# A change to a kernel

A Trainium2 kernel in raw Bass. Each change is traced through the code before it is run; then its result is given, and at the end why.

## The inputs

From the reference program:

~~~python
D_MODEL = 1024
BATCH = 1
SEQ = 512
DEPTH = 1
DEC_BATCH = 8
DEC_SEQ = 8
PAST_LEN = 4096
PAGE_SIZE = 128
MIX_WIDTH = D_MODEL
POOL_CH = MIX_WIDTH // 2
CONV_CH = MIX_WIDTH - POOL_CH
POOL_WINDOWS = (2, 4, 8, 16)
N_POOL_GROUPS = len(POOL_WINDOWS)
POOL_GROUP = POOL_CH // N_POOL_GROUPS
POOL_BUF = max(POOL_WINDOWS) - 1
CONV_TAPS = 31
CONV_BUF = CONV_TAPS - 1
IN_COLS = POOL_CH + 2 * CONV_CH
N_EXPERTS = 32
TOP_K = 4
D_FF = D_MODEL
SWIGLU_LIMIT = 7.0
SWIGLU_ALPHA = 1.702
MOE_BLOCK = 128
RMS_EPS = 1e-5
LN_EPS = 1e-5
kernel_name = "hymba_pool_conformer_moe_step"
_drawn_inputs = setup_inputs
def setup_inputs(seed: int = 0) -> dict:
    key = jax.random.key(seed)
    ks = jax.random.split(key, 24)
    f = jnp.float32
    nrm = lambda k, shape, s: jax.random.normal(k, shape, f) * s
    return {
        "x_prompt": nrm(ks[0], (BATCH, SEQ, D_MODEL), 1.0),
        "x_sample": nrm(ks[1], (DEC_BATCH, DEC_SEQ, D_MODEL), 1.0),
        "state_pool": nrm(ks[2], (DEPTH, DEC_BATCH, POOL_BUF, POOL_CH), 1.0),
        "state_conv": nrm(ks[3], (DEPTH, DEC_BATCH, CONV_BUF, CONV_CH), 0.5),
        "g_mix": 1.0 + nrm(ks[4], (DEPTH, D_MODEL), 0.1),
        "w_in": nrm(ks[5], (DEPTH, D_MODEL, IN_COLS), D_MODEL ** -0.5),
        "pool_w": nrm(ks[6], (DEPTH, N_POOL_GROUPS, POOL_GROUP, POOL_GROUP), POOL_GROUP ** -0.5),
        "pool_scale": 1.0 + nrm(ks[7], (DEPTH, POOL_CH), 0.1),
        "conv_w": nrm(ks[8], (DEPTH, CONV_TAPS, CONV_CH), CONV_TAPS ** -0.5),
        "conv_b": nrm(ks[9], (DEPTH, CONV_CH), 0.01),
        "conv_ln_g": 1.0 + nrm(ks[10], (DEPTH, CONV_CH), 0.1),
        "conv_ln_b": nrm(ks[11], (DEPTH, CONV_CH), 0.01),
        "w_out": nrm(ks[12], (DEPTH, MIX_WIDTH, D_MODEL), MIX_WIDTH ** -0.5),
        "g_moe": 1.0 + nrm(ks[13], (DEPTH, D_MODEL), 0.1),
        "w_router": nrm(ks[14], (DEPTH, D_MODEL, N_EXPERTS), D_MODEL ** -0.5),
        "b_router": nrm(ks[15], (DEPTH, N_EXPERTS), 0.01),
        "w_gate_up": nrm(ks[16], (DEPTH, N_EXPERTS, D_MODEL, 2 * D_FF), D_MODEL ** -0.5),
        "b_gate_up": nrm(ks[17], (DEPTH, N_EXPERTS, 2 * D_FF), 0.01),
        "w_down": nrm(ks[18], (DEPTH, N_EXPERTS, D_FF, D_MODEL), D_FF ** -0.5),
        "b_down": nrm(ks[19], (DEPTH, N_EXPERTS, D_MODEL), 0.01),
        "g_final": 1.0 + nrm(ks[20], (D_MODEL,), 0.1),
    }
def setup_inputs(seed=0):
    import zlib
    import numpy as np
    out = dict(_drawn_inputs(seed))
    spreads = {}
    factors = {'conv_ln_b': 2.997, 'b_gate_up': 8.0, 'b_down': 8.0, 'b_router': 2.718}
    for name, (base, spread) in spreads.items():
        noise = np.random.default_rng([zlib.crc32(name.encode()), seed]).standard_normal(out[name].shape)
        drawn = base * np.exp(spread * noise) if base else spread * noise
        out[name] = __import__('jax').numpy.asarray(drawn.astype(out[name].dtype))
    for name, factor in factors.items():
        out[name] = (out[name] * factor).astype(out[name].dtype)
    return out
~~~

## The kernel

This version passes the check below. Parts that the changes do not touch are left out, as marked.

~~~python
from contextlib import ExitStack
import concourse.bass as bass
# ... lines 3 to 8 stand in the diff
ALU = mybir.AluOpType
ACT = mybir.ActivationFunctionType
AX = mybir.AxisListType
WINDOWS = (2, 4, 8, 16)
TOP_K = 4
RMS_EPS = 1e-5
LN_EPS = 1e-5
# ... lines 16 to 22 stand in the diff
                    w_gate_up, b_gate_up, w_down, b_down, g_final,
                    y_prompt, y_sample, pool_prompt, conv_prompt, pool_sample, conv_sample,
                    normed_dram, rows_dram):
    _, SEQ, D = x_prompt.shape
    NB, NT, _ = x_sample.shape
    NS = NB * NT
    T = SEQ + NS
    CH = pool_scale.shape[1]
    G = CH // P
    TAPS = conv_w.shape[1]
    PB, CB = state_pool.shape[2], state_conv.shape[2]
    E = w_router.shape[2]
    K = D // P
    FF = w_down.shape[2]
    KF = FF // P
    rows = [P] * (SEQ // P) + [NS]
    J = len(rows)
# ... lines 40 to 49 stand in the diff
            return ctx.enter_context(nc.sbuf_tensor(name, shape, dt))
        def sem(name):
            return ctx.enter_context(nc.semaphore(name))
# ... lines 53 to 90 stand in the diff
        cwT = sb("cwT", [P, G, TAPS])
        ident = sb("ident", [P, P])
        before = sb("before", [P, P], F16)
        ones = sb("ones", [P, P], F16)
# ... lines 95 to 101 stand in the diff
        mv = sb("mv", [P, J, 2])
        st = sb("st", [P, 6])
        lnr = sb("lnr", [P, 2, J])
        fix = sb("fix", [P, PB])
# ... lines 106 to 115 left out
        desti = sb("desti", [P, 3, J, TOP_K], I32)
        dmod = sb("dmod", [P, 2, J, TOP_K])
        nth = sb("nth", [P, TOP_K])
        none = sb("none", [P, COLS])
# ... lines 120 to 145 stand in the diff
        s_proj, s_sig, s_glu, s_u, s_convp, s_convs, s_z, s_pm, s_pool = (
            sem(n) for n in ("s_proj", "s_sig", "s_glu", "s_u", "s_convp", "s_convs", "s_z", "s_pm", "s_pool"))
        s_tail, s_tailev, s_cache, s_lnf, s_var, s_std, s_nrm, s_lnb, s_conv = (
            sem(n) for n in ("s_tail", "s_tailev", "s_cache", "s_lnf", "s_var", "s_std", "s_nrm", "s_lnb", "s_conv"))
# ... lines 150 to 158 stand in the diff
        s_comb, s_ss3, s_rs3, s_fin, s_out = (sem(n) for n in ("s_comb", "s_ss3", "s_rs3", "s_fin", "s_out"))
        s_L = sem("s_L")
        s_hrst = [sem(f"s_hrst{i}") for i in range(2)]
        s_tout = [sem(f"s_tout{i}") for i in range(2)]
        s_newest = sem("s_newest")
        s_row = sem("s_row")
# ... lines 165 to 181 stand in the diff
        def n_loops(eng):
            eng.wait_ge(s_tab, 2)
            return eng.value_load(nit_i[0:1, 1:2], min_val=E // 2 - 1, max_val=(E + MAX_OVER) // 2 - 1)
        def chunk_view(s, a):
            return ring[:, s, :].rearrange("p (a n) -> p a n", a=a)
        @block.sync
        def _(sp):
            for j in range(J):
                src = x_prompt[0, j * P:(j + 1) * P, :] if j < J - 1 else x_sample.rearrange("b t d -> (b t) d")
# ... lines 191 to 218 stand in the diff
            nit = n_loops(sp)
            with sp.Fori(0, nit) as it:
                e = [sp.value_load(blk_i[0:1, bass.ds(2 * it + n, 1)], min_val=0, max_val=E - 1) for n in (1, 2, 3)]
                for u in range(2):
# ... lines 223 to 229 stand in the diff
            for j in range(J):
                if j >= RING // 2:
                    sp.wait_ge(s_comb, TOP_K * (j - RING // 2 + 1))
                sp.dma_start(choices(j), rows_dram[j * P * TOP_K:(j * P + rows[j]) * TOP_K, :].rearrange("(p k) n -> p (k n)", k=TOP_K)
                             ).then_inc(s_gat[j], 16)
        @block.gpsimd
        def _(g):
# ... lines 237 to 256 left out
            def gather(n0, it):
                n = n0 + 2 * it
                b = n0 % 2
                g.wait_ge(s_idx, n + 1)
                if n0 >= 2:
                    g.wait_ge(s_txd, n - 1)
                g.sem_inc(s_issued, 1)
                g.indirect_dma_start(row_buf[b][:, :], None, normed_dram[:, :],
                                     bass.IndirectOffsetOnAxis(ap=idx_cur[b][:, 0:1], axis=0),
                                     bounds_check=T - 1, oob_is_err=False).then_inc(s_xg[b], 16)
            def scatter(i0, it):
                i, b = i0 + 2 * it, i0 % 2
                g.wait_ge(s_row, i + 1)
                g.wait_ge(s_y, i + 1)
                g.sem_inc(s_issued, 1)
                g.indirect_dma_start(rows_dram[:, :], bass.IndirectOffsetOnAxis(ap=row_cur[b][:, 0:1], axis=0),
                                     y_sb[b][:, :], None, bounds_check=TOP_K * T - 1, oob_is_err=False).then_inc(s_yst[b], 16)
            for n, (src, own, ready) in enumerate(((u_s, PB, s_u), (glu_s, CB, s_glu))):
                g.wait_ge(ready, 2 * G)
# ... lines 276 to 289 stand in the diff
            for n, (v, a) in enumerate(((g_mix, 8), (g_moe, 8), (pool_scale, 4), (conv_b, 4), (conv_ln_g, 4), (conv_ln_b, 4))):
                r = (0, 8, 16, 20, 24, 28)[n]
                act.dma_start(vec_rows[r:r + a, :], v[0].rearrange("(k p) -> k p", p=P)).then_inc(s_vec, 16)
            act.dma_start(cw_rows, conv_w[0]).then_inc(s_vec, 16)
            act.dma_start(sp_rows, state_pool[0].rearrange("b r c -> (b r) c")).then_inc(s_vec, 16)
            for a in range(2):
                act.dma_start(sc_rows[:, a, :], state_conv[0, a * NB // 2:(a + 1) * NB // 2].rearrange("b r c -> (b r) c")).then_inc(s_vec, 16)
# ... lines 297 to 304 stand in the diff
                return act.activation(out=s, in_=src, func=ACT.Square, accum_out=out)
# ... lines 306 to 312 stand in the diff
            act.wait_ge(s_rs, 1)
            for j in range(J):
                if j >= 2:
                    act.wait_ge(s_tx, 2 * (j - 1))
                act.activation(out=row_buf[j % 2][0:rows[j], :], in_=h[0:rows[j], j, :], func=ACT.Copy,
                               scale=ss[0:rows[j], 2, j:j + 1]).then_inc(s_xr, 1)
# ... lines 319 to 354 left out
            for j in range(J):
                act.wait_ge(s_lnb, j + 1)
                for c in range(G):
                    act.activation(out=yT[:, G + c, j * P:j * P + rows[j]], in_=ps[:, 4 + j % 2, c * P:c * P + rows[j]],
                                   func=ACT.Silu, scale=lng[:, c:c + 1], bias=lnb[:, c:c + 1]).then_inc(s_conv, 1)
# ... lines 360 to 414 stand in the diff
                               bias=eps[0:r, :]).then_inc(s_ss3, 1)
                act.wait_ge(s_fin, j + 1)
                dst = y_prompt[0, j * P:(j + 1) * P, :] if j < J - 1 else y_sample.rearrange("b t d -> (b t) d")
# ... lines 418 to 420 left out
        def _(dve):
            chain = [0]
            def link(ins):
                chain[0] += 1
                ins.then_inc(s_chain, 1)
                dve.wait_ge(s_chain, chain[0])
# ... lines 427 to 438 left out
            def scaled(out, half, gT, r):
                return dve.tensor_tensor(out, ps[:, half, :].rearrange("p (k t) -> p k t", k=HALF)[:, :, 0:r],
                                         gT[:, HALF * half:HALF * half + HALF].unsqueeze(2).to_broadcast([P, HALF, r]), ALU.mult)
# ... lines 442 to 495 left out
            for j in range(J):
                r, bank = rows[j], (0, 1, 2, 3, 6)[j]
                if j >= 2:
# ... lines 499 to 509 stand in the diff
                dve.tensor_tensor(L[0:r, j, :], ps[0:r, 4, j * E:(j + 1) * E], br[0:r, :], ALU.add).then_inc(s_L, 1)
# ... lines 511 to 514 left out
            for j in range(J):
# ... lines 516 to 528 stand in the diff
            for j in range(J):
                last = dve.tensor_tensor(oh[:, j], iota_s[:, 0:E].unsqueeze(1).to_broadcast([P, TOP_K, E]),
                                         idxf[:, j, :].unsqueeze(2).to_broadcast([P, TOP_K, E]), ALU.is_equal)
# ... lines 532 to 570 left out
            for j in range(J):
# ... lines 572 to 578 left out
                dve.tensor_scalar(inB[:, :, 0, :], inB[:, :, 0, :], tokid[:, j:j + 1], None, ALU.mult).then_inc(s_ab, 1)
            dve.tensor_copy(blk_e[:, 0:E], iota_s[:, 0:E])
            link(dve.tensor_tensor(cmp[:], iota_s[:, 0:COLS - E].unsqueeze(2).to_broadcast([P, COLS - E, E]),
# ... lines 582 to 588 stand in the diff
            dve.tensor_scalar(nit_i[:, 1:2], nit_i[:, 0:1], 1, None, ALU.arith_shift_right).then_inc(s_tab, 1)
            dve.wait_ge(s_inv, J)
            choice = ps[:, 4, J * E + COLS:J * E + 2 * COLS]
# ... lines 592 to 596 left out
            def tokens(i0, it):
                b = i0 % 2
                if i0 >= 2:
                    dve.wait_ge(s_xg[b], 16 * (i0 // 2) + 16 * it)
                dve.tensor_copy(idx_cur[b][:], slot_tok[:, bass.ds(i0 + 2 * it, 1)]).then_inc(s_idx, 1)
            def places(i0, it):
                b = i0 % 2
                if i0 >= 2:
                    dve.wait_ge(s_yst[b], 16 * (i0 // 2) + 16 * it)
# ... lines 606 to 654 stand in the diff
                for k in range(TOP_K):
                    n = j * TOP_K + k
# ... lines 657 to 667 left out
        def _(pe):
# ... lines 669 to 680 left out
            def turn(src, r, first, ready, done):
                for half in range(2):
                    if first is not None:
                        pe.wait_ge(ready, first + half)
                    for m in range(HALF):
                        k = HALF * half + m
                        last = pe.transpose(ps[:, half, m * P:m * P + r], src[0:r, k * P:(k + 1) * P], ident[0:r, 0:r])
                    last.then_inc(done, 1)
            for j in range(J):
                pe.wait_ge(s_xr, j + 1)
# ... lines 691 to 711 stand in the diff
                    last = pe.transpose(ps[0:r, bank, c * P:(c + 1) * P], src(c), ident[:])
                last.then_inc(s_tail, 1)
            tails_of(lambda c: u_p[:, c, PB + SEQ - PB:], PB, 0)
# ... lines 715 to 739 left out
            for j in range(J):
                r = rows[j]
                pe.wait_ge(s_nrm, j + 1)
                if j >= 2:
                    pe.wait_ge(s_conv, G * (j - 1))
# ... lines 745 to 752 stand in the diff
                if j >= 2:
# ... lines 754 to 760 stand in the diff
                r = rows[j]
                pe.wait_ge(s_hr, j + 1)
                turn(row_buf[j % 2], r, 2 * j - 1 if j else None, s_hnT, s_rt)
# ... lines 764 to 766 left out
                for k in range(K):
# ... lines 768 to 777 stand in the diff
            output(1)
            pe.wait_ge(s_conv, G * J)
            for j in range(J):
# ... lines 781 to 790 stand in the diff
                    pe.matmul(ps[:, 5, j * E:(j + 1) * E], lhsT=ones[:], rhs=mask[:, i, :], start=i == 0, stop=False)
                r = rows[j]
                pe.matmul(ps[:, 5, j * E:(j + 1) * E], lhsT=before[0:r, :], rhs=mask[0:r, j, :], start=j == 0, stop=True)
            for j in range(J):
                r = rows[j]
                last = pe.matmul(ps[:, 5, J * E:(J + 1) * E], lhsT=ones[0:r, :], rhs=mask[0:r, j, :], start=j == 0, stop=j == J - 1)
            last.then_inc(s_rank, 1)
            for j in range(J):
                r = rows[j]
                pe.wait_ge(s_ab, j + 1)
                for k in range(TOP_K):
                    last = pe.matmul(ps[:, 4, J * E:J * E + 2 * COLS], lhsT=inA[0:r, k, :], rhs=inB[0:r, k, :, :],
# ... lines 803 to 865 stand in the diff
            turn_x(2, 0)
            down(0, 0)
            turn_h(1, 0)
            nit = n_loops(pe)
            with pe.Fori(0, nit) as it:
                for u in range(2):
                    gate_up(2 + u, it)
# ... lines 873 to 879 stand in the diff
_OUTS = [(1, 512, 1024), (8, 8, 1024), (1, 1, 15, 512), (1, 1, 30, 512), (1, 8, 15, 512), (1, 8, 30, 512)]
# ... lines 881 to 891 left out
    for i, shape in enumerate(_OUTS):
# ... lines 893 to 898 left out
~~~

## The check

Each version is built for the chip and then run in the instruction-level simulator with its race detector on. The run must end, and the outputs must be finite and agree with the reference within bounds. A version can fail by a data race, a semaphore race, a deadlock, NaN or inf, wrong values, a read of memory that it has not written, or a refusal by the build. The simulator fills memory that was never written with NaN and refuses most reads of bytes that still belong to an earlier tile. The race detector takes semaphore waits and drains, with what follows from them, as order. Queue order serves between TensorE's matmuls and transposes, except in the row-tile case below; on another engine it does not order a compute instruction's write after an earlier compute instruction's read, whatever the distance. It also counts as data races, when nothing orders them, two engines on one PSUM bank and 32-partition quadrant, reads included; two matmuls from different row tiles of one tiling mode into one bank and quadrant; and two Pool instructions in which different Q7 cores both read or both write the same 16 partitions, the cores being counted from each operand's start partition. A wait on an engine's compute instruction covers its earlier compute instructions. Most reads of SBUF or PSUM bytes last written under another tensor's name are refused, padding included.

## Change 1, to the kernel above

~~~diff
--- before.py
+++ after.py
@@ -3,6 +3,7 @@
 from concourse import mybir
 P = 128
 F32 = mybir.dt.float32
+F32R = mybir.dt.float32r
 F16 = mybir.dt.float16
 I32 = mybir.dt.int32
 U32 = mybir.dt.uint32
@@ -16,7 +17,7 @@
 NO_ROW = 1 << 16
 LIMIT = 7.0
 ALPHA = 1.702
-RING = 8
+RING = 4
 SLOT = 2048
 def hybrid_moe_step(nc, x_prompt, x_sample, state_pool, state_conv, g_mix, w_in, pool_w, pool_scale,
                     conv_w, conv_b, conv_ln_g, conv_ln_b, w_out, g_moe, w_router, b_router,
@@ -40,10 +41,9 @@
     MAX_OVER = TOP_K * T // P
     COLS = E + MAX_OVER + 2
     GU_CHUNKS, DN_CHUNKS = K, KF // 2
-    IN_CHUNKS, OUT_CHUNKS = 6, K // 2
-    MIX_CHUNKS = IN_CHUNKS + OUT_CHUNKS
+    IN_CHUNKS = 6
     assert D == 1024 and CH == 512 and FF == D and SEQ == 512 and NS == 64
-    assert (2 * (GU_CHUNKS + DN_CHUNKS)) % RING == 0
+    assert GU_CHUNKS % RING == 0 and DN_CHUNKS == RING
     HALF = 4
     with ExitStack() as ctx:
         def sb(name, shape, dt=F32):
@@ -53,38 +53,6 @@
         ring = sb("ring", [P, RING, SLOT])
         h = sb("h", [P, J, D])
         row_buf = [sb(f"row_buf{i}", [P, D]) for i in range(2)]
-        xT = [sb(f"xT{i}", [P, K, P]) for i in range(2)]
-        mixT = sb("mixT", [P, K, T])
-        xnT = mixT
-        yT = mixT
-        u_p = sb("u_p", [P, G, PB + SEQ])
-        u_s = sb("u_s", [P, G, NB, PB + NT])
-        glu_p = sb("glu_p", [P, G, CB + SEQ])
-        glu_s = sb("glu_s", [P, G, NB, CB + NT])
-        shared = sb("shared", [P, 2, G * T])
-        conv = shared[:, 0, :].rearrange("p (c t) -> p c t", c=G)
-        z = shared[:, 1, :].rearrange("p (c t) -> p c t", c=G)
-        flat = shared[:, :, :].rearrange("p a n -> p (a n)")
-        gate_s, up_s, sig_s = (flat[:, n * FF:(n + 1) * FF] for n in range(3))
-        sig_p = [sb(f"sig_p{i}", [P, T]) for i in range(2)]
-        win_p = [sb(f"win_p{i}", [P, PB + SEQ]) for i in range(2)]
-        win_s = [sb(f"win_s{i}", [P, NB, PB + NT]) for i in range(2)]
-        newest = [xT[i][:, 0:2, :].rearrange("p k t -> p (k t)").rearrange("p (c t) -> p c t", c=G) for i in range(2)]
-        spare = mixT[:, :, :].rearrange("p k t -> p (k t)")
-        hT = spare[:, 0:FF].rearrange("p (k t) -> p k t", k=KF)
-        gfin = spare[:, FF:FF + D]
-        oh = spare[:, 2048:2048 + J * TOP_K * E].rearrange("p (j k e) -> p j k e", j=J, k=TOP_K)
-        inA = spare[:, 3840:3840 + TOP_K * P // 2].bitcast(F16).rearrange("p (k s) -> p k s", k=TOP_K)
-        inB = spare[:, 4096:4096 + TOP_K * COLS].bitcast(F16).rearrange("p (k a n) -> p k a n", k=TOP_K, a=2)
-        cmp = spare[:, 3072:3072 + (COLS - E) * E].rearrange("p (n e) -> p n e", e=E)
-        y_sb = [sb(f"y_sb{i}", [P, D]) for i in range(2)]
-        bias = sb("bias", [E, 2 * FF + D])
-        vec_rows = sb("vec_rows", [32, P])
-        cw_rows = y_sb[0][0:TAPS, CH:2 * CH]
-        sp_rows = y_sb[0][0:NB * PB, 0:CH]
-        sc_rows = y_sb[1][0:NB // 2 * CB, :].rearrange("p (a n) -> p a n", a=2)
-        tails = [y_sb[0][:, 512:1024], sb("tail1", [64, CH])]
-        poolw = sb("poolw", [P, G, P])
         router = sb("router", [P, K, E])
         br = sb("br", [P, E])
         vecT = sb("vecT", [P, 32])
@@ -95,7 +63,8 @@
         iota_s = sb("iota_s", [P, P])
         tokid = sb("tokid", [P, J])
         base1 = sb("base1", [P, E])
-        part = sb("part", [P, 1])
+        part = sb("part", [2 * E, 1])
+        low = sb("low", [2 * E, 1])
         inv = sb("inv", [P, PB])
         eps = sb("eps", [P, 1])
         ss = sb("ss", [P, 4, J])
@@ -120,26 +89,74 @@
         tok_f = sb("tok_f", [P, COLS])
         blk_e = sb("blk_e", [P, COLS])
         blk_i = sb("blk_i", [1, COLS], I32)
-        selm = sb("selm", [E, COLS])
+        selm = sb("selm", [2 * E, COLS])
         slot_tok = sb("slot_tok", [P, COLS], U32)
         slot_row = sb("slot_row", [P, COLS], U32)
         idx_cur = [sb(f"idx_cur{i}", [P, 1], U32) for i in range(2)]
         row_cur = [sb(f"row_cur{i}", [P, 1], U32) for i in range(2)]
-        sel_cur = [sb(f"sel_cur{i}", [E, P]) for i in range(2)]
+        sel_cur = [sb(f"sel_cur{i}", [2 * E, P], F32R) for i in range(2)]
         nit_f = sb("nit_f", [P, 2])
         nit_i = sb("nit_i", [P, 2], I32)
         ps = ctx.enter_context(nc.psum_tensor("ps", [P, 8, 512], F32))
         psg = ps[:, 4:6, :].rearrange("p b n -> p (b n)")
         psu = ps[:, 6:8, :].rearrange("p b n -> p (b n)")
         psd = ps[:, 2:4, :].rearrange("p b n -> p (b n)")
-        gmixT, gmoeT = vecT[:, 0:8], vecT[:, 8:16]
+        pst = ps[:, 0:2, :].rearrange("p b n -> p (b n)")
+        with ExitStack() as mix:
+            def mb(name, shape, dt=F32):
+                return mix.enter_context(nc.sbuf_tensor(name, shape, dt))
+            wout = mb("wout", [P, K, D])
+            shared = mb("shared", [P, 2, G * T])
+            u_p = mb("u_p", [P, G, PB + SEQ])
+            u_s = mb("u_s", [P, G, NB, PB + NT])
+            glu_p = mb("glu_p", [P, G, CB + SEQ])
+            glu_s = mb("glu_s", [P, G, NB, CB + NT])
+            win_p = [mb(f"win_p{i}", [P, PB + SEQ]) for i in range(2)]
+            win_s = [mb(f"win_s{i}", [P, NB, PB + NT]) for i in range(2)]
+            sig_p = [mb(f"sig_p{i}", [P, T]) for i in range(2)]
+            stage = [mb(f"stage{i}", [P, D]) for i in range(2)]
+            xT = [mb(f"xT{i}", [P, K, P]) for i in range(2)]
+            vec_rows = mb("vec_rows", [32, P])
+            poolw = mb("poolw", [P, G, P])
+            gmoe = mb("gmoe", [P, D])
+            mixT = mb("mixT", [P, K, T])
+        xnT = mixT
+        yT = mixT
+        conv = shared[:, 0, :].rearrange("p (c t) -> p c t", c=G)
+        z = shared[:, 1, :].rearrange("p (c t) -> p c t", c=G)
+        junk = shared[:, 0, 0:D]
+        cw_rows = stage[0][0:TAPS, CH:2 * CH]
+        sp_rows = stage[0][0:NB * PB, 0:CH]
+        sc_rows = stage[1][0:NB // 2 * CB, :].rearrange("p (a n) -> p a n", a=2)
+        tails = [stage[0][:, 512:1024], stage[1][:, 0:512]]
+        newest = [xT[i][:, 0:2, :].rearrange("p k t -> p (k t)").rearrange("p (c t) -> p c t", c=G) for i in range(2)]
+        spare = mixT[:, :, :].rearrange("p k t -> p (k t)")
+        oh = spare[:, 2048:2048 + J * TOP_K * E].rearrange("p (j k e) -> p j k e", j=J, k=TOP_K)
+        cmp = spare[:, 3072:3072 + (COLS - E) * E].rearrange("p (n e) -> p n e", e=E)
+        inA = spare[:, 3840:3840 + TOP_K * P // 2].bitcast(F16).rearrange("p (k s) -> p k s", k=TOP_K)
+        inB = spare[:, 4096:4096 + TOP_K * COLS].bitcast(F16).rearrange("p (k a n) -> p k a n", k=TOP_K, a=2)
+        w_hi = sb("w_hi", [P, RING, SLOT], F32R)
+        w_lo = sb("w_lo", [P, RING, SLOT], F32R)
+        swi = sb("swi", [P, 3 * FF])
+        bias = sb("bias", [2 * E, 2 * FF + D], F32R)
+        x_hi, x_lo = sb("x_hi", [P, K, P], F32R), sb("x_lo", [P, K, P], F32R)
+        h_hi, h_lo = sb("h_hi", [P, KF, P], F32R), sb("h_lo", [P, KF, P], F32R)
+        y_sb = [sb(f"y_sb{i}", [P, D]) for i in range(2)]
+        gfin = sb("gfin", [P, D])
+        gate_s, up_s, sig_s = (swi[:, n * FF:(n + 1) * FF] for n in range(3))
+        bias_raw = swi[0:2 * E, :]
+        gmixT = vecT[:, 0:8]
         pscale, convb, lng, lnb = (vecT[:, 16 + 4 * n:20 + 4 * n] for n in range(4))
         s_cst = sem("s_cst")
         s_pad = sem("s_pad")
         s_vec = sem("s_vec")
         s_x = [sem(f"s_x{j}") for j in range(J)]
         s_ring = [sem(f"s_ring{n}") for n in range(RING)]
+        s_win = sem("s_win")
+        s_hi, s_lo = sem("s_hi"), sem("s_lo")
         s_used = sem("s_used")
+        s_wout, s_gmoe, s_biasp, s_dsel = sem("s_wout"), sem("s_gmoe"), sem("s_biasp"), sem("s_dsel")
+        s_x_hi, s_x_lo, s_h_hi, s_h_lo = (sem(n) for n in ("s_x_hi", "s_x_lo", "s_h_hi", "s_h_lo"))
         s_poolw, s_router, s_bias, s_gfin = sem("s_poolw"), sem("s_router"), sem("s_bias"), sem("s_gfin")
         s_tsmall, s_small = sem("s_tsmall"), sem("s_small")
         s_ss, s_rs, s_xr, s_tx, s_xnT = (sem(n) for n in ("s_ss", "s_rs", "s_xr", "s_tx", "s_xnT"))
@@ -150,9 +167,9 @@
         s_op, s_h, s_ss2, s_rs2, s_hr, s_rt, s_hnT, s_log, s_mask = (
             sem(n) for n in ("s_op", "s_h", "s_ss2", "s_rs2", "s_hr", "s_rt", "s_hnT", "s_log", "s_mask"))
         s_vs, s_exp, s_rank, s_ab, s_inv, s_tab = (sem(n) for n in ("s_vs", "s_exp", "s_rank", "s_ab", "s_inv", "s_tab"))
-        s_idx, s_sel, s_txd, s_xT, s_gu, s_gs, s_free, s_act, s_hdn = (
-            sem(n) for n in ("s_idx", "s_sel", "s_txd", "s_xT", "s_gu", "s_gs", "s_free", "s_act", "s_hdn"))
-        s_up, s_thd, s_hT, s_down, s_y, s_bump = (sem(n) for n in ("s_up", "s_thd", "s_hT", "s_down", "s_y", "s_bump"))
+        s_idx, s_sel, s_txd, s_gu, s_gs, s_free, s_act, s_hdn = (
+            sem(n) for n in ("s_idx", "s_sel", "s_txd", "s_gu", "s_gs", "s_free", "s_act", "s_hdn"))
+        s_thd, s_down, s_y = (sem(n) for n in ("s_thd", "s_down", "s_y"))
         s_xg = [sem(f"s_xg{i}") for i in range(2)]
         s_yst = [sem(f"s_yst{i}") for i in range(2)]
         s_gat = [sem(f"s_gat{i}") for i in range(J)]
@@ -165,17 +182,14 @@
         s_issued = sem("s_issued")
         s_chain = sem("s_chain")
         block = ctx.enter_context(nc.Block(no_gpsimd_drain=True))
-        RING_BASE = [48, 48, 32, 32, 32, 32, 16, 16]
-        def slot_of(c0):
-            return (c0 + MIX_CHUNKS) % RING
-        def landed(c0, it):
-            s = slot_of(c0)
-            uses = (c0 + MIX_CHUNKS) // RING - (2 if s < 2 else 1) + 1
-            return RING_BASE[s] + 16 * uses + it * (16 * 2 * (GU_CHUNKS + DN_CHUNKS) // RING)
+        RING_BASE = [64, 64, 32, 32]
+        PER_LOOP = 2 * (GU_CHUNKS + DN_CHUNKS)
         def gu_chunk(i0):
             return 0 if i0 == 0 else 12 * i0 - 4
-        def dn_chunk(i0):
-            return 12 * i0 + 16
+        def dn_chunk(i0, last=False):
+            return 12 * i0 + (8 if last else 16)
+        def landed(c0, it):
+            return RING_BASE[c0 % RING] + 16 * (c0 // RING + 1) + 16 * PER_LOOP // RING * it
         def choices(j):
             s = 2 * j % RING
             return ring[0:rows[j], s:s + 2, :].rearrange("p s n -> p (s n)")
@@ -191,28 +205,29 @@
                 sp.dma_start(h[0:rows[j], j, :], src).then_inc(s_x[j], 16)
             win = w_in[0].rearrange("(k p) n -> p k n", p=P)
             for q in range(IN_CHUNKS):
+                if q >= RING:
+                    sp.wait_ge(s_win, q - RING + 1)
                 for a in range(2):
                     col = CH + (a * G + q) * P if q < G else ((q - G) * 2 + a) * P
-                    dst = ring[:, q, a * K * P:(a + 1) * K * P].rearrange("p (k n) -> p k n", k=K)
-                    sp.dma_start(dst, win[:, :, col:col + P]).then_inc(s_ring[q], 16)
-            for m in range(OUT_CHUNKS):
-                n = IN_CHUNKS + m
-                if n >= RING:
-                    sp.wait_ge(s_used, n - RING + 1)
-                sp.dma_start(chunk_view(n % RING, 2),
-                             w_out[0].rearrange("(k p) n -> p k n", p=P)[:, 2 * m:2 * m + 2, :]).then_inc(s_ring[n % RING], 16)
+                    dst = ring[:, q % RING, a * K * P:(a + 1) * K * P].rearrange("p (k n) -> p k n", k=K)
+                    sp.dma_start(dst, win[:, :, col:col + P]).then_inc(s_ring[q % RING], 16)
+                if q == RING - 1:
+                    sp.dma_start(wout[:], w_out[0].rearrange("(k p) n -> p k n", p=P)).then_inc(s_wout, 16)
             def load(c0, it, src, a):
-                sp.wait_ge(s_used, c0 + MIX_CHUNKS - RING + 1 + 24 * it)
-                dst = chunk_view(slot_of(c0), a) if a > 1 else ring[:, slot_of(c0), :]
-                sp.dma_start(dst, src).then_inc(s_ring[slot_of(c0)], 16)
+                if c0 >= RING:
+                    sp.wait_ge(s_lo, c0 - RING + 1 + PER_LOOP * it)
+                else:
+                    sp.wait_ge(s_win, (5, 6, 3, 4)[c0])
+                dst = chunk_view(c0 % RING, a) if a > 1 else ring[:, c0 % RING, :]
+                sp.dma_start(dst, src).then_inc(s_ring[c0 % RING], 16)
             def load_gu(i0, it, e):
                 w = w_gate_up[0, bass.ds(e, 1), :, :].rearrange("a (k p) n -> p (a k) n", p=P)
                 for k in range(GU_CHUNKS):
                     load(gu_chunk(i0) + k, it, w[:, k, :], 1)
-            def load_dn(i0, it, e, c0=None):
+            def load_dn(i0, it, e, last=False):
                 w = w_down[0, bass.ds(e, 1), :, :].rearrange("a (k p) n -> p (a k) n", p=P)
                 for m in range(DN_CHUNKS):
-                    load((dn_chunk(i0) if c0 is None else c0) + m, it, w[:, 2 * m:2 * m + 2, :], 2)
+                    load(dn_chunk(i0, last) + m, it, w[:, 2 * m:2 * m + 2, :], 2)
             load_gu(0, 0, 0)
             load_gu(1, 0, 1)
             load_dn(0, 0, 0)
@@ -223,7 +238,7 @@
                     load_gu(2 + u, it, e[u + 1])
                     load_dn(1 + u, it, e[u])
             e = sp.value_load(blk_i[0:1, bass.ds(2 * nit + 1, 1)], min_val=0, max_val=E - 1)
-            load_dn(1, nit, e, c0=gu_chunk(2))
+            load_dn(1, nit, e, last=True)
             sp.wait_ge(s_down, 2 + 2 * nit)
             sp.wait_ge(s_yst[0], 16 * (nit + 1))
             sp.wait_ge(s_yst[1], 16 * (nit + 1))
@@ -276,14 +291,14 @@
                 g.tensor_copy(newest[n].rearrange("p c (b t) -> p c b t", b=NB), src[:, :, :, own:]).then_inc(s_newest, 1)
             g.wait_ge(s_hrst[0], 16 * 3)
             g.wait_ge(s_hrst[1], 16 * 2)
-            for n0 in range(3):
+            for n0 in range(4):
                 gather(n0, 0)
-            scatter(0, 0)
             nit = n_loops(g)
             with g.Fori(0, nit) as it:
                 for u in range(2):
-                    gather(3 + u, it)
-                    scatter(1 + u, it)
+                    scatter(u, it)
+                    gather(4 + u, it)
+            scatter(0, nit)
             scatter(1, nit)
         @block.scalar
         def _(act):
@@ -297,8 +312,7 @@
             act.dma_start(poolw[:], pool_w[0].rearrange("g p n -> p g n")).then_inc(s_poolw, 16)
             act.dma_start(router[:], w_router[0].rearrange("(k p) n -> p k n", p=P)).then_inc(s_router, 16)
             act.dma_start(br[:], b_router.to_broadcast([P, E])).then_inc(s_router, 16)
-            act.dma_start(bias[:, 0:2 * FF], b_gate_up[0]).then_inc(s_bias, 16)
-            act.dma_start(bias[:, 2 * FF:], b_down[0]).then_inc(s_bias, 16)
+            act.dma_start(gmoe[:], g_moe.to_broadcast([P, D])).then_inc(s_gmoe, 16)
             act.dma_start(pool_sample[0, :, 0:PB - NT, :], state_pool[0, :, NT:, :]).then_inc(s_cache, 16)
             act.dma_start(conv_sample[0, :, 0:CB - NT, :], state_conv[0, :, NT:, :]).then_inc(s_cache, 16)
             def squares(src, out, r, s):
@@ -306,7 +320,7 @@
             act.wait_ge(s_pad, 8)
             for j in range(J):
                 act.wait_ge(s_x[j], 16)
-                act.activation(out=flat[0:rows[j], 0:D], in_=h[0:rows[j], j, :], func=ACT.Square,
+                act.activation(out=junk[0:rows[j], :], in_=h[0:rows[j], j, :], func=ACT.Square,
                                accum_out=ss[0:rows[j], 0, j:j + 1]).then_inc(s_ss, 1)
                 act.wait_ge(s_ss, j + 1)
             act.activation(out=ss[:, 1, :], in_=ss[:, 0, :], func=ACT.Sqrt, scale=1.0 / D, bias=eps[:]).then_inc(s_ss, 1)
@@ -360,55 +374,76 @@
             for j in range(J):
                 r = rows[j]
                 act.wait_ge(s_h, j + 1)
-                act.activation(out=flat[0:r, 0:D], in_=h[0:r, j, :], func=ACT.Square,
+                act.activation(out=junk[0:r, :], in_=h[0:r, j, :], func=ACT.Square,
                                accum_out=ss[0:r, 0, j:j + 1]).then_inc(s_ss2, 1)
                 act.wait_ge(s_ss2, 2 * j + 1)
                 act.activation(out=ss[0:r, 1, j:j + 1], in_=ss[0:r, 0, j:j + 1], func=ACT.Sqrt, scale=1.0 / D,
                                bias=eps[0:r, :]).then_inc(s_ss2, 1)
-                act.wait_ge(s_rs2, j + 1)
-                if j >= 2:
-                    act.wait_ge(s_rt, 2 * (j - 1))
-                    act.wait_ge(s_hrst[j % 2], 16 * (j // 2))
-                act.activation(out=row_buf[j % 2][0:r, :], in_=h[0:r, j, :], func=ACT.Copy,
-                               scale=ss[0:r, 3, j:j + 1]).then_inc(s_hr, 1)
                 act.wait_ge(s_hr, j + 1)
                 act.dma_start(normed_dram[j * P:j * P + r, :], row_buf[j % 2][0:r, :]).then_inc(s_hrst[j % 2], 16)
-            act.dma_start(gfin, g_final.rearrange("(a n) -> a n", a=1).to_broadcast([P, D])).then_inc(s_gfin, 16)
+                for half in range(2):
+                    act.wait_ge(s_rt, 2 * j + half + 1)
+                    act.activation(out=xT[j % 2][:, HALF * half:HALF * half + HALF, 0:r],
+                                   in_=ps[:, half, :].rearrange("p (k t) -> p k t", k=HALF)[:, :, 0:r],
+                                   func=ACT.Copy).then_inc(s_hnT, 1)
+            for a in range(2):
+                act.dma_start(bias_raw[a * E:(a + 1) * E, 0:2 * FF], b_gate_up[0]).then_inc(s_bias, 16)
+                act.dma_start(bias_raw[a * E:(a + 1) * E, 2 * FF:], b_down[0]).then_inc(s_bias, 16)
             act.wait_ge(s_vs, 1)
             act.activation(out=gates[:], in_=dmod[:, 0], func=ACT.Exp).then_inc(s_exp, 1)
-            def sigmoid(i0, it):
+            def high(c0, it):
+                act.wait_ge(s_ring[c0 % RING], landed(c0, it))
+                if c0 >= RING:
+                    act.wait_ge(s_used, c0 - RING + 1 + PER_LOOP * it)
+                act.activation(out=w_hi[:, c0 % RING, :], in_=ring[:, c0 % RING, :], func=ACT.Copy).then_inc(s_hi, 1)
+            def x_high(i0, it):
+                act.wait_ge(s_txd, i0 + 1 + 2 * it)
+                act.activation(out=x_hi[:].rearrange("p k t -> p (k t)"), in_=pst, func=ACT.Copy).then_inc(s_x_hi, 1)
+            def h_high(i0, it):
+                act.wait_ge(s_thd, i0 + 1 + 2 * it)
+                act.activation(out=h_hi[:].rearrange("p k t -> p (k t)"), in_=pst, func=ACT.Copy, scale=1.0 / ALPHA).then_inc(s_h_hi, 1)
+            def silu(i0, it):
                 act.wait_ge(s_gs, i0 + 1 + 2 * it)
-                act.activation(out=sig_s, in_=gate_s, func=ACT.Sigmoid, scale=ALPHA).then_inc(s_act, 1)
-            def hidden(i0, it):
-                act.wait_ge(s_thd, i0 + 1 + 2 * it)
-                act.activation(out=spare[:, 0:FF], in_=ps[:, 0:2, :].rearrange("p b n -> p (b n)"),
-                               func=ACT.Copy).then_inc(s_hT, 1)
+                act.activation(out=sig_s, in_=gate_s, func=ACT.Silu, scale=ALPHA).then_inc(s_act, 1)
             def result(i0, it):
                 act.wait_ge(s_row, i0 + 1 + 2 * it)
                 act.wait_ge(s_down, i0 + 1 + 2 * it)
                 act.activation(out=y_sb[i0 % 2][:], in_=psd, func=ACT.Copy).then_inc(s_y, 1)
+            def step(i0, it):
+                for k in range(GU_CHUNKS):
+                    high(gu_chunk(i0) + k, it)
+                    if k == RING - 1:
+                        if i0 >= 2:
+                            result(i0 - 2, it)
+                        if i0 >= 1:
+                            h_high(i0 - 1, it)
+                if i0 >= 1:
+                    for m in range(DN_CHUNKS):
+                        high(dn_chunk(i0 - 1) + m, it)
+                x_high(i0 + 1, it)
+                silu(i0, it)
             act.wait_ge(s_cache, 32)
             for n in range(2):
                 act.wait_ge(s_tout[n], 32)
-            act.wait_ge(s_bump, 1)
-            sigmoid(0, 0)
-            hidden(0, 0)
-            sigmoid(1, 0)
-            result(0, 0)
-            hidden(1, 0)
+            act.wait_ge(s_bias, 64)
+            act.activation(out=bias[:], in_=bias_raw, func=ACT.Copy).then_inc(s_biasp, 1)
+            x_high(0, 0)
+            step(0, 0)
+            step(1, 0)
             nit = n_loops(act)
             with act.Fori(0, nit) as it:
-                sigmoid(2, it)
-                result(1, it)
-                hidden(2, it)
-                sigmoid(3, it)
-                result(2, it)
-                hidden(3, it)
+                step(2, it)
+                step(3, it)
+            result(0, nit)
+            h_high(1, nit)
+            for m in range(DN_CHUNKS):
+                high(dn_chunk(1, last=True) + m, nit)
             result(1, nit)
+            act.dma_start(gfin[:], g_final.rearrange("(a n) -> a n", a=1).to_broadcast([P, D])).then_inc(s_gfin, 16)
             for j in range(J):
                 r = rows[j]
                 act.wait_ge(s_comb, TOP_K * (j + 1))
-                act.activation(out=flat[0:r, 0:D], in_=h[0:r, j, :], func=ACT.Square,
+                act.activation(out=gate_s[0:r, :], in_=h[0:r, j, :], func=ACT.Square,
                                accum_out=ss[0:r, 0, j:j + 1]).then_inc(s_ss3, 1)
                 act.wait_ge(s_ss3, 2 * j + 1)
                 act.activation(out=ss[0:r, 1, j:j + 1], in_=ss[0:r, 0, j:j + 1], func=ACT.Sqrt, scale=1.0 / D,
@@ -499,11 +534,7 @@
                     dve.wait_ge(s_lnb, j - 1)
                 dve.tensor_scalar(sig_p[j % 2][0:r, 0:CH], ps[0:r, bank, :], mv[0:r, j, 0:1], lnr[0:r, 1, j:j + 1],
                                   ALU.subtract, ALU.mult).then_inc(s_nrm, 1)
-            def scores(j):
-                r = rows[j]
-                for half in range(2):
-                    dve.wait_ge(s_rt, 2 * j + half + 1)
-                    scaled(xT[j % 2][:, HALF * half:HALF * half + HALF, 0:r], half, gmoeT, r).then_inc(s_hnT, 1)
+            dve.wait_ge(s_gmoe, 16)
             def topk(j):
                 r = rows[j]
                 dve.wait_ge(s_log, j + 1)
@@ -516,13 +547,15 @@
                 r, b = rows[j], 6 - 4 * (j % 2)
                 dve.wait_ge(s_op, j + 1)
                 dve.tensor_tensor(h[0:r, j, :], h[0:r, j, :], ps[0:r, b:b + 2, :].rearrange("p b n -> p (b n)"), ALU.add).then_inc(s_h, 1)
-                if j >= 1:
-                    scores(j - 1)
                 dve.wait_ge(s_ss2, 2 * j + 2)
-                dve.reciprocal(ss[0:r, 3, j:j + 1], ss[0:r, 1, j:j + 1]).then_inc(s_rs2, 1)
+                link(dve.reciprocal(ss[0:r, 3, j:j + 1], ss[0:r, 1, j:j + 1]))
+                if j >= 2:
+                    dve.wait_ge(s_rt, 2 * (j - 1))
+                    dve.wait_ge(s_hrst[j % 2], 16 * (j // 2))
+                dve.scalar_tensor_tensor(out=row_buf[j % 2][0:r, :], in0=h[0:r, j, :], scalar=ss[0:r, 3, j:j + 1],
+                                         in1=gmoe[0:r, :], op0=ALU.mult, op1=ALU.mult).then_inc(s_hr, 1)
                 if j >= 1:
                     topk(j - 1)
-            scores(J - 1)
             topk(J - 1)
             dve.tensor_tensor(dmod[:, 0], v8[:, :, 0:TOP_K], v8[:, :, 0:1].to_broadcast([P, J, TOP_K]), ALU.subtract).then_inc(s_vs, 1)
             link(dve.tensor_copy(idxf[:], i8[:, :, 0:TOP_K]))
@@ -582,7 +615,9 @@
                                    total.unsqueeze(1).to_broadcast([P, COLS - E, E]), ALU.is_ge))
             link(dve.tensor_reduce(blk_e[:, E:], cmp[:], AX.X, ALU.add))
             link(dve.tensor_scalar(blk_e[:, E:], blk_e[:, E:], float(E - 1), None, ALU.min))
-            link(dve.tensor_scalar(selm[:], blk_e[0:E, :], part[0:E, :], None, ALU.is_equal))
+            link(dve.tensor_scalar(low[:], part[:], float(E), float(-E), ALU.is_ge, ALU.mult))
+            link(dve.tensor_tensor(low[:], low[:], part[:], ALU.add))
+            link(dve.tensor_scalar(selm[:], blk_e[0:2 * E, :], low[:], None, ALU.is_equal))
             dve.tensor_copy(blk_i[:], blk_e[0:1, :]).then_inc(s_tab, 1)
             link(dve.tensor_scalar(nit_f[:, 0:1], total[:, E - 1:E], float(E - 1), None, ALU.add))
             link(dve.tensor_copy(nit_i[:, 0:1], nit_f[:, 0:1]))
@@ -606,49 +641,57 @@
                 dve.tensor_copy(row_cur[b][:], slot_row[:, bass.ds(i0 + 2 * it, 1)]).then_inc(s_row, 1)
             def select(i0, it):
                 if i0 >= 2:
-                    dve.wait_ge(s_down, i0 - 1 + 2 * it)
-                dve.tensor_copy(sel_cur[i0 % 2][:], selm[:, bass.ds(i0 + 2 * it, 1)].to_broadcast([E, P])).then_inc(s_sel, 1)
-            def spread(i0, it):
-                i = i0 + 2 * it
-                dve.wait_ge(s_txd, i + 1)
-                for half in range(2):
-                    scaled(xT[i0 % 2][:, HALF * half:HALF * half + HALF, :], half, gmoeT, P).then_inc(s_xT, 1)
+                    dve.wait_ge(s_dsel, i0 - 1 + 2 * it)
+                dve.tensor_copy(sel_cur[i0 % 2][:], selm[:, bass.ds(i0 + 2 * it, 1)].to_broadcast([2 * E, P])).then_inc(s_sel, 1)
+            def low_part(c0, it):
+                dve.wait_ge(s_hi, c0 + 1 + PER_LOOP * it)
+                dve.tensor_tensor(w_lo[:, c0 % RING, :], ring[:, c0 % RING, :], w_hi[:, c0 % RING, :].bitcast(F32),
+                                  ALU.subtract).then_inc(s_lo, 1)
+            def x_low(i0, it):
+                dve.wait_ge(s_x_hi, i0 + 1 + 2 * it)
+                dve.tensor_tensor(x_lo[:].rearrange("p k t -> p (k t)"), pst, x_hi[:].bitcast(F32).rearrange("p k t -> p (k t)"),
+                                  ALU.subtract).then_inc(s_x_lo, 1)
+            def h_low(i0, it):
+                dve.wait_ge(s_h_hi, i0 + 1 + 2 * it)
+                dve.scalar_tensor_tensor(out=h_lo[:].rearrange("p k t -> p (k t)"), in0=pst, scalar=1.0 / ALPHA,
+                                         in1=h_hi[:].bitcast(F32).rearrange("p k t -> p (k t)"),
+                                         op0=ALU.mult, op1=ALU.subtract).then_inc(s_h_lo, 1)
             def swiglu(i0, it):
                 i = i0 + 2 * it
                 dve.wait_ge(s_gu, i + 1)
                 dve.tensor_scalar(gate_s, psg, LIMIT, None, ALU.min).then_inc(s_gs, 1)
                 dve.tensor_scalar(up_s, psu, LIMIT, -LIMIT, ALU.min, ALU.max).then_inc(s_free, 1)
                 dve.wait_ge(s_free, i + 1)
-                dve.wait_ge(s_gs, i + 1)
-                dve.scalar_tensor_tensor(out=up_s, in0=up_s, scalar=1.0, in1=gate_s, op0=ALU.add, op1=ALU.mult).then_inc(s_up, 1)
-                dve.wait_ge(s_up, i + 1)
                 dve.wait_ge(s_act, i + 1)
-                dve.tensor_tensor(up_s, up_s, sig_s, ALU.mult).then_inc(s_hdn, 1)
-                dve.wait_ge(s_hdn, i + 1)
+                dve.scalar_tensor_tensor(out=up_s, in0=up_s, scalar=1.0, in1=sig_s, op0=ALU.add, op1=ALU.mult).then_inc(s_hdn, 1)
+            def step(i0, it):
+                tokens(i0 + 2, it)
+                for k in range(GU_CHUNKS):
+                    low_part(gu_chunk(i0) + k, it)
+                    if k == RING - 1 and i0 >= 1:
+                        h_low(i0 - 1, it)
+                if i0 >= 1:
+                    for m in range(DN_CHUNKS):
+                        low_part(dn_chunk(i0 - 1) + m, it)
+                swiglu(i0, it)
+                x_low(i0 + 1, it)
+                select(i0 + 1, it)
+                places(i0, it)
             tokens(0, 0)
             tokens(1, 0)
-            places(0, 0)
-            places(1, 0)
             select(0, 0)
-            dve.wait_ge(s_hnT, 2 * J)
-            dve.engine_nop().then_inc(s_bump, 1)
-            spread(0, 0)
-            select(1, 0)
-            for i0 in range(2):
-                tokens(i0 + 2, 0)
-                spread(i0 + 1, 0)
-                swiglu(i0, 0)
-                if i0:
-                    select(2, 0)
-                    places(2, 0)
+            dve.wait_ge(s_biasp, 1)
+            dve.tensor_tensor(bias[E:2 * E, :], bias_raw[E:2 * E, :], bias[E:2 * E, :].bitcast(F32), ALU.subtract).then_inc(s_biasp, 1)
+            x_low(0, 0)
+            step(0, 0)
+            step(1, 0)
             nit = n_loops(dve)
             with dve.Fori(0, nit) as it:
-                for u in range(2):
-                    tokens(4 + u, it)
-                    spread(3 + u, it)
-                    swiglu(2 + u, it)
-                    select(3 + u, it)
-                    places(3 + u, it)
+                step(2, it)
+                step(3, it)
+            h_low(1, nit)
+            for m in range(DN_CHUNKS):
+                low_part(dn_chunk(1, last=True) + m, nit)
             dve.wait_ge(s_gfin, 16)
             for j in range(J):
                 r = rows[j]
@@ -691,21 +734,20 @@
                 turn(row_buf[j % 2], rows[j], 2 * j - 1 if j else None, s_xnT, s_tx)
             pe.wait_ge(s_xnT, 2 * J)
             for q in range(IN_CHUNKS):
-                pe.wait_ge(s_ring[q], 32)
+                pe.wait_ge(s_ring[q % RING], 32 * (q // RING + 1))
                 b = 2 + 2 * (q % 2)
                 if q in (2, 3, 4, 5):
                     pe.wait_ge(s_glu, 2 * (q - 1))
                 for a in range(2):
-                    w = ring[:, q, a * K * P:(a + 1) * K * P].rearrange("p (k n) -> p k n", k=K)
+                    w = ring[:, q % RING, a * K * P:(a + 1) * K * P].rearrange("p (k n) -> p k n", k=K)
                     for k in range(K):
                         pe.matmul(ps[:, b + a, :], lhsT=w[:, k, :], rhs=xnT[:, k, 0:SEQ], start=k == 0, stop=k == K - 1)
                     for k in range(K):
                         last = pe.matmul(ps[:, 6 + q % 2, a * NS:(a + 1) * NS], lhsT=w[:, k, :], rhs=xnT[:, k, SEQ:T],
                                          start=k == 0, stop=k == K - 1)
                 last.then_inc(s_proj, 1)
-                pe.nop().then_inc(s_used, 1) if False else None
                 pe.wait_ge(s_proj, q + 1)
-                pe.sem_inc(s_used, 1)
+                pe.sem_inc(s_win, 1)
             pe.wait_ge(s_u, 2 * G)
             def tails_of(src, r, bank):
                 for c in range(G):
@@ -745,8 +787,6 @@
                 for c in range(G):
                     last = pe.transpose(ps[:, 4 + j % 2, c * P:c * P + r], sig_p[j % 2][0:r, c * P:(c + 1) * P], ident[0:r, 0:r])
                 last.then_inc(s_lnb, 1)
-            def wout(k):
-                return chunk_view((IN_CHUNKS + k // 2) % RING, 2)[:, k % 2, :]
             def output(j):
                 r, b = rows[j], 6 - 4 * (j % 2)
                 pe.wait_ge(s_conv, G * (j + 1))
@@ -754,7 +794,7 @@
                     pe.wait_ge(s_h, j - 1)
                 for k in range(K):
                     for n in range(2):
-                        last = pe.matmul(ps[0:r, b + n, :], lhsT=yT[:, k, j * P:j * P + r], rhs=wout(k)[:, n * 512:(n + 1) * 512],
+                        last = pe.matmul(ps[0:r, b + n, :], lhsT=yT[:, k, j * P:j * P + r], rhs=wout[:, k, n * 512:(n + 1) * 512],
                                          start=k == 0, stop=k == K - 1)
                 last.then_inc(s_op, 1)
             def logits(j):
@@ -768,10 +808,7 @@
                     last = pe.matmul(ps[0:r, 4, j * E:(j + 1) * E], lhsT=xT[j % 2][:, k, 0:r], rhs=router[:, k, :],
                                      start=k == 0, stop=k == K - 1)
                 last.then_inc(s_log, 1)
-            pe.wait_ge(s_ring[6], 16)
-            pe.wait_ge(s_ring[7], 16)
-            pe.wait_ge(s_ring[0], 48)
-            pe.wait_ge(s_ring[1], 48)
+            pe.wait_ge(s_wout, 16)
             pe.wait_ge(s_router, 32)
             pe.wait_ge(s_nrm, J)
             output(0)
@@ -781,10 +818,6 @@
                 logits(j)
                 if j + 2 < J:
                     output(j + 2)
-                if j + 2 == J - 1:
-                    pe.wait_ge(s_op, J)
-                    for _ in range(OUT_CHUNKS):
-                        pe.sem_inc(s_used, 1)
             pe.wait_ge(s_mask, 1)
             for j in range(J):
                 for i in range(j):
@@ -803,63 +836,63 @@
                                      start=j == 0 and k == 0, stop=j == J - 1 and k == TOP_K - 1)
                 last.then_inc(s_inv, 1)
             def turn_x(i0, it):
-                b, i = i0 % 2, i0 + 2 * it
+                i, b = i0 + 2 * it, i0 % 2
                 pe.wait_ge(s_xg[b], 16 * (i0 // 2 + 1) + 16 * it)
                 if i0 >= 2:
-                    pe.wait_ge(s_hT, i - 1)
+                    pe.wait_ge(s_h_lo, i - 1)
                 for k in range(K):
                     last = pe.transpose(ps[:, k // HALF, k % HALF * P:(k % HALF + 1) * P], row_buf[b][:, k * P:(k + 1) * P], ident[:])
                 last.then_inc(s_txd, 1)
             def turn_h(i0, it):
                 i = i0 + 2 * it
                 pe.wait_ge(s_hdn, i + 1)
-                pe.wait_ge(s_xT, 2 * i + 4)
+                pe.wait_ge(s_x_lo, i + 2)
                 for k in range(KF):
                     last = pe.transpose(ps[:, k // HALF, k % HALF * P:(k % HALF + 1) * P], up_s[:, k * P:(k + 1) * P], ident[:])
                 last.then_inc(s_thd, 1)
+            def product(banks, hi, lo, whi, wlo, stop):
+                for lhs, w in ((hi, whi), (hi, wlo), (lo, whi)):
+                    for n in range(banks.shape[1]):
+                        last = pe.matmul(banks[:, n, :], lhsT=lhs, rhs=w[:, n * 512:(n + 1) * 512], start=False,
+                                         stop=stop and lhs is lo)
+                return last
             def gate_up(i0, it):
                 i, b = i0 + 2 * it, i0 % 2
-                pe.wait_ge(s_xT, 2 * i + 2)
+                pe.wait_ge(s_x_lo, i + 1)
                 pe.wait_ge(s_sel, i + 1)
                 if i0:
                     pe.wait_ge(s_free, i)
-                    pe.wait_ge(s_gs, i)
                 for n in range(4):
                     pe.matmul(ps[:, 4 + n, :], lhsT=sel_cur[b][:], rhs=bias[:, n * 512:(n + 1) * 512], start=True, stop=False)
                 for k in range(K):
                     c = gu_chunk(i0) + k
-                    pe.wait_ge(s_ring[slot_of(c)], landed(c, it))
-                    for n in range(4):
-                        last = pe.matmul(ps[:, 4 + n, :], lhsT=xT[b][:, k, :], rhs=ring[:, slot_of(c), n * 512:(n + 1) * 512],
-                                         start=False, stop=k == K - 1)
+                    pe.wait_ge(s_lo, c + 1 + PER_LOOP * it)
+                    last = product(ps[:, 4:8, :], x_hi[:, k, :], x_lo[:, k, :], w_hi[:, c % RING, :], w_lo[:, c % RING, :], k == K - 1)
                     last.then_inc(s_used if k < K - 1 else s_gu, 1)
                 pe.wait_ge(s_gu, i + 1)
                 pe.sem_inc(s_used, 1)
-            def down(i0, it, c0=None):
+            def down(i0, it, last_block=False):
                 i, b = i0 + 2 * it, i0 % 2
-                pe.wait_ge(s_hT, i + 1)
+                pe.wait_ge(s_h_lo, i + 1)
                 if i0:
                     pe.wait_ge(s_y, i)
                 for n in range(2):
-                    pe.matmul(ps[:, 2 + n, :], lhsT=sel_cur[b][:], rhs=bias[:, 2 * FF + n * 512:2 * FF + (n + 1) * 512],
-                              start=True, stop=False)
+                    last = pe.matmul(ps[:, 2 + n, :], lhsT=sel_cur[b][:], rhs=bias[:, 2 * FF + n * 512:2 * FF + (n + 1) * 512],
+                                     start=True, stop=False)
+                last.then_inc(s_dsel, 1)
                 for k in range(KF):
-                    c = (dn_chunk(i0) if c0 is None else c0) + k // 2
+                    c = dn_chunk(i0, last_block) + k // 2
                     if k % 2 == 0:
-                        pe.wait_ge(s_ring[slot_of(c)], landed(c, it))
-                    for n in range(2):
-                        last = pe.matmul(ps[:, 2 + n, :], lhsT=hT[:, k, :],
-                                         rhs=chunk_view(slot_of(c), 2)[:, k % 2, n * 512:(n + 1) * 512],
-                                         start=False, stop=k == KF - 1)
+                        pe.wait_ge(s_lo, c + 1 + PER_LOOP * it)
+                    part_of = slice(k % 2 * D, (k % 2 + 1) * D)
+                    last = product(ps[:, 2:4, :], h_hi[:, k, :], h_lo[:, k, :], w_hi[:, c % RING, part_of], w_lo[:, c % RING, part_of], k == KF - 1)
                     if k % 2:
                         last.then_inc(s_used if k < KF - 1 else s_down, 1)
                 pe.wait_ge(s_down, i + 1)
                 pe.sem_inc(s_used, 1)
-            pe.wait_ge(s_bias, 32)
-            pe.wait_ge(s_bump, 1)
+            pe.wait_ge(s_biasp, 2)
             turn_x(0, 0)
             gate_up(0, 0)
-            pe.wait_ge(s_xT, 2)
             turn_x(1, 0)
             turn_h(0, 0)
             gate_up(1, 0)
@@ -873,7 +906,7 @@
                     turn_x(3 + u, it)
                     down(1 + u, it)
                     turn_h(2 + u, it)
-            down(1, nit, c0=gu_chunk(2))
+            down(1, nit, last_block=True)
 _INS = ["x_prompt", "x_sample", "state_pool", "state_conv", "g_mix", "w_in", "pool_w", "pool_scale", "conv_w", "conv_b",
         "conv_ln_g", "conv_ln_b", "w_out", "g_moe", "w_router", "b_router", "w_gate_up", "b_gate_up", "w_down", "b_down",
         "g_final"]
~~~

### Trace

1. Hunks in order.
 - F32R added; RING 8→4; `OUT_CHUNKS` and `MIX_CHUNKS` dropped.
 - Mixing buffers move into a nested `mix` stack that closes. Then `w_hi, w_lo, swi, bias, x_hi, x_lo, h_hi, h_lo, y_sb, gfin` are allocated over the same bytes.
 - `part`, `selm`, `sel_cur` and `bias` go to 64 rows, with new `low`. New semaphores: `s_win, s_hi, s_lo, s_wout, s_gmoe, s_biasp, s_dsel, s_x_hi, s_x_lo, s_h_hi, s_h_lo`.
 - SP: new ring waits, and `w_out` loaded whole.
 - Pool: four gathers first, scatters moved into the loop.
 - ACT: `xT` copies, high parts, Silu. DVE: `row_buf` scaled by `gmoe`, low parts. PE: three-term `product`.

2. Space. In bytes per partition the mix stack is wout 32768, shared 18432, u_p 8432, u_s 2944, glu_p 8672, glu_s 4864, win_p 4216, win_s 1472, sig_p 4608, stage 8192, xT 8192, vec_rows 512, poolw 2048, gmoe 4096, mixT 18432: 127880. The replacement set ends at 118784. With ring, h and row_buf (61440) the sum is about 189 K of about 212,800, leaving some 23 K for small tensors. Part of that list is left out, but what is printed is small.

3. Do overlays meet live old data?
 - `w_hi` [0,32768) lies on `wout`. ACT writes it after `act.wait_ge(s_vs, 1)`, which DVE raises after `topk(J-1)`, itself after all `s_log`. PE's outputs precede those logits.
 - `swi` [65536,77824) lies on glu_p, glu_s and win_p[0]. Its DMA follows ACT's waits on `s_hr` J and `s_rt` 2J, so earlier DVE and PE work is covered.
 - `bias` and `x_hi` reach `stage`, whose tails are being stored. `act.wait_ge(s_tout[n], 32)` stands before both writes.
 - `h_lo` and `y_sb[0]` touch gmoe and mixT, last read before `s_vs`.
 - `gfin` [114688,118784) meets `oh`, but loads only after the loop.

4. Are new names read before their bytes are written? `bias_raw` gets four DMAs covering 64 rows × 3072 columns, waited as 64. ACT writes all of `bias`; DVE waits `s_biasp` 1 and rewrites rows 32–63 from inputs both starting at partition 32. `swiglu` later overwrites `swi` after DVE's own read: its `s_gu` wait follows PE's `pe.wait_ge(s_biasp, 2)`, so the order exists. `tails[1]` now lies on `sc_rows`; its evacuation follows PE's tail transposes, which follow the cache transposes in PE order.

5. Ring. Input chunks put 64 on `s_ring` 0 and 1 and 32 on 2 and 3, matching `RING_BASE`. Chunk 0 waits `s_win` 5 (q=4 was slot 0's last use), chunk 1 waits 6, chunks 2 and 3 wait 3 and 4. `landed(0,0)`=80 and the step per loop is 96=6·16. Load order is 0–7, 8–15, 16–19, then 20–27, 28–31, 32–39, 40–43, and last 20+24·nit. `step` consumes them in that order. Chunk c waits `s_lo` c−3, the low part of c−4, and that DVE op waited for ACT's read by `s_hi`.

6. `w_hi` and `w_lo` reuse. `high` waits `s_used` c−3; PE adds 8 per gate_up and 4 per down, in chunk order. `low_part` inherits this through `s_hi`. Loops agree: chunk 24 needs 21, chunk 20 consumed by gate_up(2).

7. Deadlock test, first trips. ACT step(1): high 8–11, `h_high(0)` (turn_h(0) precedes gate_up(1)), 12–19, `x_high(2)` (turn_x(2) needs `s_h_lo` 1, given by DVE after chunk 11), then silu(1). DVE swiglu(1) waits for that silu; turn_h(1) needs `s_hdn` 2 and `s_x_lo` 3, both after it. Middle, step(2): result(0) needs `s_row` 1 and `s_down` 1; down(1) needs `s_y` 1; select(3) needs `s_dsel` 2 from down(1), which waits on nothing later. Pool: scatter(0) needs `s_y` 1, gather(4) `s_idx` 5 and `s_txd` 3, all available. Last: result(0,nit), h_high, down chunks, result(1,nit) match PE's final down. No cycle shows.

8. PSUM. Banks 0–1: PE, ACT copy, DVE subtract by `s_x_hi`, then turn_h by `s_x_lo`; the h path has the same shape. Does losing the `s_gs` wait in gate_up matter? The `s_free` op is DVE's later one, so it covers the gate read. The DVE subtract has one PSUM input, within what the Trainium skill's PSUM page allows.

9. Bank 4 in the logits loop is the delicate place. Formerly `s_hnT` came from DVE's `scores(j)`, placed after `topk(j-1)`, so it ordered DVE's bank-4 read before PE's next logits. Now ACT raises `s_hnT` without that link. Does something else close it? Three lines before `for k in range(K):` in `logits` are left out, and `s_L` is raised on exactly that DVE read. Whether PE waits on `s_L` there is not printed, so no finding rests on it.

10. `xT`, `x_hi` and `h_hi` reuse: `x_high(1)` waits `s_txd` 2, and turn_x(1) follows gate_up(0) on PE. turn_h(1) follows down(0), so `h_hi` is free. `xT[j%2]` is rewritten after turn j, which follows logits(j−2).

11. Extra gather: block 3+2·nit is fetched and never turned. Its index exists: the largest trip is nit=24, column 5+46=51 of 52. It lands in `row_buf[1]`; the printed tail lines do not use that buffer.

12. Values. Silu(αg)=αg·σ(αg), and `1.0 / ALPHA` in `h_high` and `h_low` removes α. `gmoe` is folded into `row_buf`, so stored rows and logits both carry it. `product` adds hi·hi, hi·lo, lo·hi; only lo·lo is lost. `start=True` stands on the bias matmul of each bank. `low` maps rows 32–63 to 0–31, so hi and lo bias rows are both picked. Every matmul operand pair is F32R, written by an engine as F32R.

13. Weighing: no printed line fails. The riskiest new accesses are the overlays on the closed stack, closed by `act.wait_ge(s_vs, 1)` and the `s_tout` waits; next is the bank-4 order of step 9, resting on unprinted lines. A pass is forecast, with a PSUM race as the chief alternative.

Verdict before the run: it passes the check (chance of passing: 70 in 100).

### Result

The version passed the check.

## Why change 1 passed

A near version failed with a data race:

~~~text
RaceCondition: Single-core race (core 0)
WRITE(row_cur1) without proper synchronization with prior op READ(row_cur1) that updates s_yst1 to 16, but this WRITE only waited on s_yst1 >= 0.
Prior Instruction I-530 :  PL DMACopy out=[dt.float32@choice_rows_dram_set:[[1024, 2304], [1, 1024]]] in=[dt.float32@y_sb1_set:[[1024, 128], [1, 1024]], dt.uint32@row_cur1_set:[[1, 128], [1, 1]], R[Pool_val_2303_528]] queue=qPoolDynamic mode=Copy oob_is_err=False cce_op=AluOpType.bypass single_packet=False ant_dge_precooked=False  update:S[s_yst1]+=16
[cut]
~~~

From that version to this one:

~~~diff
--- before.py
+++ after.py
@@ -674,8 +674,8 @@
                     for m in range(DN_CHUNKS):
                         low_part(dn_chunk(i0 - 1) + m, it)
-                    places(i0 - 1, it)
                 swiglu(i0, it)
                 x_low(i0 + 1, it)
                 select(i0 + 1, it)
+                places(i0, it)
             tokens(0, 0)
             tokens(1, 0)
@@ -691,5 +691,4 @@
                 step(3, it)
             h_low(1, nit)
-            places(1, nit)
             for m in range(DN_CHUNKS):
                 low_part(dn_chunk(1, last=True) + m, nit)
~~~

The delicate line is the `if i0 >= 2:` in `places`. Only those calls wait on `s_yst[b]`, the completion of the scatter that reads `row_cur[b]`, before DVE overwrites it. So a call whose static `i0` is 0 or 1 must happen only once per buffer.

The version keeps to that. `step` ends with `places(i0, it)`: `step(0, 0)` and `step(1, 0)` make the two unguarded first writes. In the loop `i0` is 2 or 3, so the waits are `s_yst[0]` and `s_yst[1]` at 16 + 16·it, the completions of `scatter(0, it)` and `scatter(1, it)`. No cycle follows: ACT's `result(0, it)` comes within `step(2, it)`, and Pool scatters before it gathers.

The near version called `places(i0 - 1, it)`. In `step(2, it)` that is `places(1, it)`, repeated each trip with no `s_yst` wait, as was `places(1, nit)` after the loop. Its message says so: a write of `row_cur1` that "only waited on s_yst1 >= 0", against the indirect DMA that brings `s_yst1` to 16. The write is not named; likely it is the next trip's.

The rule is in the message, and the Trainium skill's DMA page gives the same for data landing: the ordering available is the completion semaphore.

The trace in hindsight. The forecast was right, but the trace never tested the `row_cur` reuse that the near run shows to be the fragile place. Step 7 used `s_row` and `s_y`, not `s_yst`, and step 13 put the overlays first. Steps 3 to 7 do close the overlays that they name, the ring and the loop order, and their counts hold on recount; step 3 passes over `w_lo`, `x_lo`, `h_hi` and `y_sb[1]`, which lie on the closed stack too.

Step 12 is false in "Every matmul operand pair is F32R": that holds in `product` and the bias matmuls, while `yT` with `wout` is F32 and `before` with `mask` is not F32R.

Step 9 rested on left-out lines; the pass settles, for the simulator, that bank 4 is ordered. The space total of step 2, partly unprinted, is settled by the build.

To carry over. When a call inside a hardware loop is shifted by one block, check that its static index still passes any Python guard that emits the buffer-reuse wait; an index meant for the first trip drops the wait on every trip.
